# A change to a kernel

A Trainium2 kernel in Tile. Each change is traced through the code before it is run; then its result is given, and at the end why.

## The inputs

From the reference program:

~~~python
D_MODEL = 1024
BATCH = 1
SEQ = 256
DEPTH = 2
N_META = 16
GRID_W = 64
HEAD_DIM = 64
EPS = 1e-6
SSD_HEADS = 4
SSD_HEAD_DIM = 64
SSD_INNER = SSD_HEADS * SSD_HEAD_DIM
SSD_GROUPS = 2
SSD_STATE = 128
SSD_CONV = 5
SSD_CHUNK = 128
SSD_CONV_DIM = SSD_INNER + 2 * SSD_GROUPS * SSD_STATE
GLA_HEADS = 4
GLA_DK = 32
GLA_DV = 64
GLA_KEY = GLA_HEADS * GLA_DK
GLA_VAL = GLA_HEADS * GLA_DV
GLA_GATE_RANK = 16
GLA_GATE_NORM = 16.0
GLA_CHUNK = 64
SWA_Q_HEADS = 4
SWA_KV_HEADS = 2
WINDOW = 128
ATT_BLOCK = 128
G2_Q_HEADS = 4
G2_KV_HEADS = 2
ROPE_THETA = 10000.0
REL_BUCKETS = 32
REL_MAX_DIST = 128
MIX_WIDTH = SSD_INNER + GLA_VAL + SWA_Q_HEADS * HEAD_DIM + G2_Q_HEADS * HEAD_DIM
FFN_DENSE = 2816
N_EXPERTS = 8
TOP_K = 2
FFN_EXPERT = 3584
IN_WIDTH = sum(IN_SIZES)
kernel_name = 'hybrid_parallel_heads_encoder'
~~~

The reference program's inputs, by name, type and shape:

~~~text
x: float32 [1, 256, 1024]
meta_tokens: float32 [16, 1024]
rel_bias: float32 [32, 4]
norm_mix_w: float32 [2, 1024]
norm_ffn_w: float32 [2, 1024]
w_in: float32 [2, 1024, 2856]
ssd_conv_w: float32 [2, 5, 768]
ssd_conv_b: float32 [2, 768]
ssd_dt_bias: float32 [2, 2, 4]
ssd_a_log: float32 [2, 2, 4]
ssd_d: float32 [2, 4]
ssd_norm_w: float32 [2, 256]
gla_gate_w2: float32 [2, 2, 16, 128]
gla_gate_b: float32 [2, 2, 128]
gla_norm_w: float32 [2, 64]
swa_sink: float32 [2, 4]
gqa_q_norm_w: float32 [2, 64]
gqa_k_norm_w: float32 [2, 64]
w_out: float32 [2, 1024, 1024]
ffn_w_gate: float32 [1, 1024, 2816]
ffn_w_up: float32 [1, 1024, 2816]
ffn_w_down: float32 [1, 2816, 1024]
moe_router: float32 [1, 1024, 8]
moe_w_gate: float32 [1, 8, 1024, 3584]
moe_w_up: float32 [1, 8, 1024, 3584]
moe_w_down: float32 [1, 8, 3584, 1024]
final_norm_w: float32 [1024]
~~~

## The kernel

This version passes the check below. Parts that the changes do not touch are left out, as marked.

~~~python
from contextlib import ExitStack
import numpy as np
import concourse.bacc as bacc
import concourse.bass as bass
import concourse.tile as tile
from concourse import bass_utils, mybir
F32 = mybir.dt.float32
F32R = mybir.dt.float32r
I32 = mybir.dt.int32
U32 = mybir.dt.uint32
AF = mybir.ActivationFunctionType
ALU = mybir.AluOpType
AX = mybir.AxisListType
PSUM = bass.MemoryType.PSUM
L = 272
NM = 16
S = 256
D = 1024
DC = 8
IN_W = 2856
# ... lines 21 to 27 stand in the diff
CHUNKS = ((0, 16), (16, 64), (80, 64), (144, 64), (208, 64))
REL0 = 271
RELW = 543
PARW = 136
def _consts():
    p = np.arange(128)
    c, off = [], {}
    def put(name, a):
        a = np.asarray(a, np.float32)
        if a.shape[0] < 128:
            a = np.concatenate([a, np.zeros((128 - a.shape[0], a.shape[1]), np.float32)])
        off[name] = (sum(x.shape[1] for x in c), a.shape[1])
        c.append(a)
    put('id', np.eye(128))
    put('bones', p[:, None] // 64 == np.arange(2)[None])
    put('hsel', p[:, None] // 32 == np.arange(4)[None])
    put('ge', p[None] >= p[:, None])
    put('le', p[None] <= p[:, None])
    put('ge4', np.arange(16)[None] >= (p % 16)[:, None])
    put('le4', np.arange(16)[None] <= (p % 16)[:, None])
    same = p[None] // 64 == p[:, None] // 64
    put('gf', same & (p[None] >= p[:, None]))
    put('gb', same & (p[None] <= p[:, None]))
# ... lines 51 to 60 left out
    t = np.arange(S)
    mp = np.arange(NM) - NM
    row = np.concatenate([mp, t // 64]).astype(np.float32)
    col = np.concatenate([mp, t % 64]).astype(np.float32)
    inv = (np.float32(10000.0) ** (-np.arange(0, 32, 2, dtype=np.float32) / np.float32(32))).astype(np.float32)
    ang = np.concatenate([row[:, None] * inv, col[:, None] * inv], axis=1)
    pr = (p % 64) // 2
    put('rc', np.cos(ang)[:, pr].T)
    put('rs', np.sin(ang)[:, pr].T)
    mf = np.ones((1, L))
    mb = np.ones((1, L))
# ... lines 72 to 76 left out
    first = np.concatenate(c, axis=1)
    k = np.arange(L)
    m = []
    for q0 in (16, 144):
        rel = k[None] - (q0 + p)[:, None]
        m.append(np.where((np.abs(rel) <= 128) | (k[None] < NM), 0.0, NEG))
    rel = k[None] - (p % 32)[:, None]
    m.append(np.where(np.abs(rel) <= 128, 0.0, NEG))
    masks = np.concatenate(m, axis=1).astype(np.float32)
# ... lines 86 to 91 left out
    oh = (b[None] == np.arange(32)[:, None]).astype(np.float32)
    moe = np.concatenate([np.repeat(1 + np.arange(128)[None], 128, 0), p[None] > p[:, None], np.ones((128, 128)),
                          np.repeat(np.arange(8)[None], 128, 0)], axis=1).astype(np.float32)
    return first, off, masks, oh, moe
def build(tc, A, out, off):
    nc = tc.nc
    ctx = ExitStack()
    V, SC, GP, PE = nc.vector, nc.scalar, nc.gpsimd, nc.tensor
    def mm(o, a, b, start=True, stop=True, skip=False):
        if skip:
            return PE.matmul(o, a, b, start=start, stop=stop, skip_group_check=True)
        return PE.matmul(o, a, b, start=start, stop=stop)
    ps = ctx.enter_context(tc.tile_pool(name='ps', bufs=1, space=PSUM))
    def bank(tag, name, bufs):
        return ps.tile([128, 512], F32, tag=tag, name=name, bufs=bufs)
    pp = lambda n='pp': bank('pp', n, 2)
    mb_ = lambda n='mm': bank('mm', n, 3)
    bm = lambda n='bm': bank('bm', n, 3)
    cg = ctx.enter_context(tc.tile_pool(name='cg', bufs=1))
    lctx = ExitStack()
    hp = ctx.enter_context(tc.tile_pool(name='hp', bufs=1, side='right'))
    hT = hp.tile([128, DC, L], F32, name='hT', tag='hT')
    cp = lctx.enter_context(tc.tile_pool(name='cp', bufs=1, side='right'))
    wa = ctx.enter_context(tc.tile_pool(name='wa', bufs=3))
    dr = ctx.enter_context(tc.tile_pool(name='dr', bufs=1, space=bass.MemoryType.DRAM))
    def wload(pool, src, nk, width):
        t = pool.tile([128, 2048], F32, tag='w', name='w')[:, :nk * width].rearrange('p (k f) -> p k f', k=nk)
        nc.sync.dma_start(t, src.rearrange('(k p) f -> p k f', p=128))
        return t
    def split(hi, lo, src, eng=None):
        a = SC.copy(hi, src)
        return a, (eng or V).tensor_tensor(lo, src, hi.bitcast(F32), op=ALU.subtract)
    def wsplit(pool, w, bufs, size=2048, parts=1, cols=False):
        k, f = w.shape[1], w.shape[2]
        hl = [pool.tile([128, size], F32R, tag=t, name=t, bufs=bufs)[:, :k * f].rearrange('p (k f) -> p k f', k=k)
              for t in ('wh', 'wl')]
        for i in range(parts):
            ks = slice(i * k // parts, (i + 1) * k // parts), slice(0, f)
            if cols:
                ks = slice(0, k), slice(i * f // parts, (i + 1) * f // parts)
            split(*[t[:, ks[0], ks[1]] for t in (*hl, w)])
        return hl
    def mm3(o, a, b, start, stop):
        PE.matmul(o, a[0], b[0], start=start, stop=False)
        PE.matmul(o, a[0], b[1], start=False, stop=False)
        PE.matmul(o, a[1], b[0], start=False, stop=stop)
    ident = cg.tile([128, 128], F32, name='ident')
    cst = cp.tile([128, A['cst'].shape[1] - 128], F32, name='cst')
# ... lines 140 to 144 left out
    par = cp.tile([128, PARW], F32, name='par')
    colsP = par[:, 0:118]
    dtb, acol = par[:8, 118:120], par[:8, 120:122]
    dskip = par[:, 122:126].rearrange('p (j l) -> p j l', j=2)
    sink = par[:, 126:134].rearrange('p (l h) -> p l h', l=2)
    sink4 = par[:, 134:136]
    w2p = cp.tile([64, 2, 2, 128], F32, name='w2p')
    selH = cp.tile([8, 4], F32R, name='selH')
    selP = cp.tile([8, 128], F32R, name='selP')
    ones = cg.tile([128, 128], F32, name='ones')
# ... lines 155 to 161 left out
    def pow_rs(s_, o_, scale, eps):
        V.tensor_scalar(o_, s_, scale, eps, op0=ALU.mult, op1=ALU.add)
        return GP.tensor_tensor(o_, o_, nhalf[:o_.shape[0], :o_.shape[1]], op=ALU.pow)
    UNITS = ((1024, 136), (1800, 128), (1160, 128), (1288, 256), (256, 256), (512, 256), (768, 256), (0, 256),
             (1544, 256), (2344, 256), (2600, 256), (1832, 256), (2088, 256))
    def load_win(l, us):
        if l == 1 or len(us) > 3:
            us = [UNITS[i] for i in ([0, 1, 2, 3, 4, 5, 6, 7, 8, 9, 10, 11, 12], [0, 1, 2, 3, 4, 5, 6, 7, 9, 8, 10, 11, 12])[l]][13 - len(us):]
        return {f0: wload(wa, A['w_in'][l, :, f0:f0 + w], DC, w) for f0, w in us}
    lnexp = 'natural_log_exp_and_others'
    tc.keep_in_program_order(SC.preload_act_table_set(lnexp))
    fctx = ExitStack()
    wx = fctx.enter_context(tc.tile_pool(name='wx', bufs=1, side='right', reuse_waits='tile'))
    sctx = ExitStack()
    st = sctx.enter_context(tc.tile_pool(name='st', bufs=1, side='right', reuse_waits='tile'))
# ... lines 177 to 179 left out
    fb = st.tile([4, RELW], F32, name='fb')
    SP.dma_start(par, A['par'])
    for c in range(0, DC, 2):
        SP.dma_start(hT[:, c:c + 2], A['hT0'][:, c:c + 2])
    SP.dma_start(ident, A['cst'][:, 0:128])
    win = load_win(0, UNITS[:0])
    win.update(load_win(0, UNITS[0:3]))
    GP.dma_start(relb, A['rel_bias'])
    GP.dma_start(oh, A['oh'])
    SP.dma_start(cst, A['cst'][:, 128:])
    SP.dma_start(w2p, A['w2p'])
    win.update(load_win(0, UNITS[3:]))
    V.memset(ones, 1.0)
# ... lines 193 to 196 left out
    def pair_wx(n):
        return wx.tile([128, DC, L], F32R, name=n, tag=n)
    uT = [pair_wx(n) for n in ('uTh', 'uTl')]
    un_ = []
    bs = mb_('stat')
    for c in range(DC):
        un_[:] = [SC.activation(uT[0][:, c, :], hT[:, c, :], AF.Copy, scale=col(c)),
                  V.scalar_tensor_tensor(uT[1][:, c, :], hT[:, c, :], col(c), uT[0][:, c, :].bitcast(F32),
                                         op0=ALU.mult, op1=ALU.subtract)]
        sq = st.tile([128, L], F32, name='sq0', bufs=4)
        GP.tensor_tensor(sq, hT[:, c, :], hT[:, c, :], op=ALU.mult)
        with tc.manual_schedule(engines={mybir.EngineType.PE}):
            for i, (o, n) in enumerate(TOK):
                last = mm(bs[:n, i:i + 1], sq[:, o:o + n], ones[:, 0:1], start=(c == 0 and i == 0), stop=(c == DC - 1), skip=True)
# ... lines 211 to 245 left out
    class Stats:
        def __init__(self, pool, eng):
            self.pool, self.eng = pool, eng
            self.acc = pool.tile([128, L], F32, name='sqa', tag='gq')
        def add(self, src, c):
# ... lines 251 to 253 left out
            sq = self.pool.tile([128, L], F32, name='sq', tag='ca', bufs=2)
# ... lines 255 to 281 left out
    def mixers(l, uT, un, wk, wx, q0, rooted=None):
        rsB = None
        mixT = []
        def put(c, ts, src):
            if not mixT:
                mixT.extend(pair(n, t) if l else wx.tile([128, DC, L], F32R, name=n, tag=t)
# ... lines 288 to 332 left out
        def projv(f0, nblk, dst, bk):
            for i in range(nblk):
# ... lines 335 to 344 left out
                else:
                    for jj, (t0, n) in enumerate(TOK):
                        if 'v' in ('xvdcp', 'dxv')[l]:
                            SC.activation(dst[:n, jj, 128 * i:128 * i + 128], b[:n, 128 * jj:128 * jj + 128], AF.Copy,
                                          scale=rsx[:n, jj:jj + 1])
# ... lines 350 to 364 left out
        dx, dn = (wk.tile([128, L], F32, name=n, tag=n)[:8] for n in ('dx', 'dn'))
# ... lines 366 to 387 left out
        V.tensor_scalar(du, dn, 1.0, None, op0=ALU.add)
# ... lines 389 to 398 left out
        SC.activation(gn, gn, AF.Ln, bias=1.0)
# ... lines 400 to 406 left out
        V.scalar_tensor_tensor(xg, xg, 0.0, gn, op0=ALU.min, op1=ALU.subtract)
# ... lines 408 to 421 left out
        SC.activation(eb, gb, AF.Exp, scale=1.0 / 16)
        last = [SC.activation(en, gb, AF.Exp, scale=-1.0 / 16)]
# ... lines 424 to 426 left out
        def steps():
# ... lines 428 to 476 left out
                    x = wk.tile([128, L + 4], F32, name='gx', tag='xp', bufs=2)[:, :NQ]
                    V.scalar_tensor_tensor(x, b[:, :NQ], 0.5, rsB[:, q0:], op0=ALU.mult, op1=ALU.mult)
                else:
                    x = wk.tile([128, L + 4], F32, name='gx', tag='xp', bufs=2)[:, :NQ]
# ... lines 481 to 507 left out
        def ssd():
# ... lines 509 to 553 left out
            b4 = mb_('cb4')
# ... lines 555 to 646 left out
            sq = zT
# ... lines 648 to 664 left out
        def head_stats(srcs, nh, scales, name, bk, raw=False):
            w = 2 * len(srcs)
            b = bk(name)
            for a, s_ in enumerate(srcs):
                sq = wk.tile([128, L], F32, name='sqm', tag='ca', bufs=2)
# ... lines 670 to 696 left out
        def gla():
# ... lines 698 to 722 left out
            for d in range(2):
                for c in ((0, 1, 2, 3) if d == 0 else (4, 3, 2, 1)):
                    if c == 0:
                        j, p0, n, par = 2, 0, 16, 0
                    else:
                        j, p0, n, par = (c - 1) // 2, 64 * ((c - 1) % 2), 64, (c - 1) % 2
# ... lines 729 to 733 left out
            def stc(d, c):
                par = 0 if c == 0 else (c - 1) % 2
# ... lines 736 to 825 left out
        def attend(j, bk, q2, kf, v, v4, swa, ch):
# ... lines 827 to 830 left out
            if j < 2:
                t0 = TOK[j][0]
                P = wk.tile([128, 4 * L], F32, name='P', tag='P', bufs=3).rearrange('p (h t) -> p h t', h=4)
# ... lines 834 to 886 left out
            P = wk.tile([128, L], F32, name='P4', tag='P4', bufs=1)
# ... lines 888 to 890 left out
            if swa:
                V.tensor_tensor(P, b[:, :L], bias4, op=ALU.add)
                src = P
                V.tensor_reduce(nm, src, axis=AX.X, op=ALU.max)
                V.tensor_scalar(nm, nm, sink4[:, l:l + 1], -1.0, op0=ALU.max, op1=ALU.mult)
            else:
                src = b[:, :L]
# ... lines 898 to 956 left out
                V.scalar_tensor_tensor(qk[:, a, :], qk[:, a, :], col(106 + 2 * i + l), K('rc'), op0=ALU.mult, op1=ALU.mult)
# ... lines 958 to 992 left out
        def rest():
            yield from rest_a()
            yield from rest_s()
# ... lines 996 to 998 left out
        ss = [(int(a[1]), a[0], tg[a[2]]) for a in ('g0b s0b g1b s1p g2p s2p', 'g0p g1b s0p s1b')[l].split() if meta or a[1] < '2']
        together(late((0, 1)[l], ssd), rest(), late(6, gla_gate), late((4, 6)[l], ssd_gate),
                 late(4, gqa), late(12, swa),
                 *[late((12, 8)[l] + (3, 1)[l] * i, stream, *a) for i, a in enumerate(ss)])
        return mixT
    tg = {'m': mb_, 'b': bm, 'p': pp}
    def w_out(l, wk, mixT, q0, done):
        ready = []
        banks = ('mmmmmmmmpbmpbmpb', 'ppppppppmmmmmmmm')[l]
        for kh in range(2):
            for n in range(2):
                w = wload(wa, A['w_out'][l, 512 * kh:512 * kh + 512, 512 * n:512 * n + 512], 4, 512)
                for m2 in range(2):
                    src = w[:, :, 256 * m2:256 * m2 + 256]
                    if l == 1:
                        t = (wf if (4 * kh + 2 * n + m2) % 3 == 2 else wo).tile([128, 2048], F32R, tag='w', name='wx')
                        hl = [t[:, 0:1024], t[:, 1024:2048]]
                    elif (4 * kh + 2 * n + m2) % 3 == 1:
                        hl = [wk.tile([128, 4 * L], F32R, tag=t, name='wx') for t in ('A1', 'A2')]
                    else:
                        t = wo.tile([128, 2048], F32R, tag='w', name='wx')
                        hl = [t[:, 0:1024], t[:, 1024:2048]]
                    hl = [t[:, :1024].rearrange('p (k f) -> p k f', k=4) for t in hl]
                    sp_ = split(hl[0], hl[1], src)
                    m = 4 * n + 2 * m2
                    for mi in range(2):
                        o = tg[banks[m + mi + 8 * kh]]('wo')[:, :L - q0]
                        for p_ in range(2):
                            for k in range(4):
                                a = hl[p_][:, k, 128 * mi:128 * mi + 128]
                                PE.matmul(o, a, mixT[0][:, 4 * kh + k, q0:], start=(p_ == k == 0), stop=(p_ == 1 and k == 3))
                                if p_ == 0:
                                    PE.matmul(o, a, mixT[1][:, 4 * kh + k, q0:], start=False, stop=False)
                        V.tensor_tensor(hT[:, m + mi, q0:], hT[:, m + mi, q0:], o, op=ALU.add)
                    if kh == 1:
                        for mi in range(2):
                            if ready:
                                done(*ready.pop())
                            ready.append((hT[:, m + mi, :], m + mi))
        with tc.high_priority(100) if l == 1 else ExitStack():
            done(*ready.pop())
        return sp_
    up = ctx.enter_context(tc.tile_pool(name='up', bufs=1, reuse_waits='tile'))
    wo = ctx.enter_context(tc.tile_pool(name='wo', bufs=2, reuse_waits='tile'))
    def pair(name, tag):
        return up.tile([128, DC * L], F32R, name=name, tag=tag).rearrange('p (c t) -> p c t', c=DC)
    def raw_split(u, h, m, w0):
        SC.activation(u[0][:, m, :], h, AF.Copy, scale=col(w0 + m))
        return V.scalar_tensor_tensor(u[1][:, m, :], h, col(w0 + m), u[0][:, m, :].bitcast(F32), op0=ALU.mult, op1=ALU.subtract)
    with tc.tile_pool(name='wk0', bufs=1, reuse_waits='tile') as wk:
        mixT = mixers(0, uT, win, wk, wx, 0)
    wf = ctx.enter_context(tc.tile_pool(name='wf', bufs=1, reuse_waits='tile'))
    mp = ctx.enter_context(tc.tile_pool(name='mp', bufs=1, reuse_waits='tile'))
    sj = mp.tile([128, 4], F32, name='sj')
    rj = mp.tile([128, 2], F32, name='rj')
    rt = mp.tile([128, DC, NE], F32, name='rt')
    fwc = mp.tile([128, DC], F32, name='fwc')
    cm = mp.tile([128, 392], F32, name='cm')
    iotaC, gt, all1, iota8 = cm[:, 0:128], cm[:, 128:256], cm[:, 256:384], cm[:, 384:392]
    with tc.tile_pool(name='fw', bufs=1, reuse_waits='tile') as fw, \
            tc.tile_pool(name='wb', bufs=2, reuse_waits='tile') as wb:
        stt = Stats(fw, V)
        uT = [pair(n, n) for n in ('uTh', 'uTl')]
        def stat_split(h, m):
            lo = raw_split(uT, h, m, 16)
            if m < 8 - 3:
                stt.add(h, m)
            elif m < 7:
                left.append((h, m))
            else:
                for a in left + [(h, m)]:
                    with tc.issue_after(lo.ins):
                        stt.add(*a)
        left = []
        w_out(0, wx, mixT, 0, stat_split)
        stt.rs(pp)
        fctx.close()
        fp = fctx.enter_context(tc.tile_pool(name='fp', bufs=1, reuse_waits='tile'))
        fcnt, rsB = [0], None
        def fload(*a):
            fcnt[0] += 1
            return wload({'a': wa, 'b': wb}['aaabb'[(fcnt[0] - 1) % 5]], *a)
        scnt = [0]
        def fsplit(w):
            scnt[0] += 1
            k, f = w.shape[1], w.shape[2]
            if scnt[0] % 3 != 2:
                hl = [fw.tile([128, 2048], F32R, tag='fw', name='fw', bufs=4)[:, :k * f].rearrange('p (k f) -> p k f', k=k)
                      for _ in range(2)]
                split(*hl, w)
# ... lines 1089 to 1091 left out
            for i in range(2):
                t = wo.tile([128, 2048], F32R, tag='w', name='wx')
                t = [t[:, 1024 * p_:1024 * p_ + k * f].rearrange('p (k f) -> p k f', k=k) for p_ in range(2)]
                split(*t, w[:, k * i:k * i + k])
                for p_ in range(2):
                    hl[p_].extend(t[p_][:, kk] for kk in range(k))
            return hl
        ff = [fp.tile([128, 22, L], F32R, name=n) for n in ('ffh', 'ffl')]
        for f0 in range(0, FFN, 256):
            ug = fload(A['ffn_w_gate'][0, :, f0:f0 + 256], DC, 256)
            uu = fload(A['ffn_w_up'][0, :, f0:f0 + 256], DC, 256)
            gh, uh = fsplit(ug), fsplit(uu)
            for i in range(2):
                bg, bu = mb_('g'), bm('u')
                for b, w in ((bg, gh), (bu, uh)):
                    for k in range(DC):
                        mm3(b[:, :L], [a[k][:, 128 * i:128 * i + 128] for a in w], [a[:, k, :] for a in uT],
                            k == 0, k == DC - 1)
                if rsB is None:
                    rsB = rs_rows(mp, pp)
                sg = fp.tile([128, L], F32, name='sg', tag='sg', bufs=2)
                V.tensor_tensor(sg, bg[:, :L], rsB, op=ALU.mult)
                SC.activation(sg, sg, AF.Silu)
                V.tensor_tensor(sg, sg, bu[:, :L], op=ALU.mult)
                split(ff[0][:, f0 // 128 + i, :], ff[1][:, f0 // 128 + i, :], sg)
        SP.dma_start(rt, A['moe_router'][0].rearrange('(k p) e -> p k e', p=128))
        SP.dma_start(cm, A['moec'])
        V.tensor_copy(fwc, colsP[:, 110:118])
        V.tensor_tensor(rt, rt, fwc[:, :, None].to_broadcast([128, DC, NE]), op=ALU.mult)
        stt = Stats(fw, V)
        uT = [pair(n, n) for n in ('uTh', 'uTl')]
        for m2 in range(4):
            b = [(mb_, bm, pp)[m2 % 3]('dn') for _ in range(2)]
            for k0, nk in ((0, 8), (8, 8), (16, 6)):
                w = fsplit(fload(A['ffn_w_down'][0, 128 * k0:128 * (k0 + nk), 256 * m2:256 * m2 + 256], nk, 256))
                for mi in range(2):
                    for k in range(nk):
                        mm3(b[mi][:, :L], [a[k][:, 128 * mi:128 * mi + 128] for a in w],
                            [a[:, k0 + k, :] for a in ff], k0 + k == 0, k0 + k == 21)
            for mi in range(2):
                m = 2 * m2 + mi
                t = fp.tile([128, L], F32, name='sg', tag='sg', bufs=2)
                V.tensor_tensor(t, b[mi][:, :L], rsB, op=ALU.mult)
                V.tensor_tensor(hT[:, m, :], hT[:, m, :], t, op=ALU.add)
                stt.add(hT[:, m, :], m)
                raw_split(uT, hT[:, m, :], m, 8)
        rooted = stt.rs()
        fctx.close()
    win = load_win(1, UNITS)
    lgp = []
    sp = ctx.enter_context(tc.tile_pool(name='sp', bufs=1, reuse_waits='tile'))
    with tc.tile_pool(name='wk1', bufs=1, reuse_waits='tile') as wk:
        mixT = mixers(1, uT, win, wk, wk, 16, rooted)
    def stat_logit(h, m):
        if not lgp:
            lgp.append(bm('lg'))
        with tc.manual_schedule(engines={mybir.EngineType.PE}):
            for j in range(2):
                t0 = TOK[j][0]
                mm(lgp[0][:, NE * j:NE * j + NE], h[:, t0:t0 + 128], rt[:, m, :], start=(m == 0 and j == 0),
                   stop=(m == DC - 1), skip=True)
        n, c = m // 4, m % 4
        if c == 0:
            hrb.extend(bm('hr') for _ in range(2))
        for j in range(2):
            t0 = TOK[j][0]
# ... lines 1158 to 1164 stand in the diff
            del hrb[:]
    hrb = []
    lctx.close()
    wb = ctx.enter_context(tc.tile_pool(name='wb2', bufs=4, side='right', reuse_waits='tile'))
    mq = ctx.enter_context(tc.tile_pool(name='mq', bufs=1, reuse_waits='tile'))
# ... lines 1170 to 1176 stand in the diff
    gat = mq.tile([128, 2, NE], F32, name='gat')
    rk = mq.tile([128, 2, NE], F32, name='rk')
    mxi = mq.tile([128, 1], I32, name='mxi')
    lg = mq.tile([128, 2, NE], F32, name='lg')
    v8 = mq.tile([128, 2, 8], F32, name='v8')
    i8 = mq.tile([128, 2, 8], U32, name='i8')
    f8 = mq.tile([128, 2, 8], F32, name='f8')
    ohs = mq.tile([128, 2, 2, NE], F32, name='ohs')
    sel = mq.tile([128, 2, NE], F32, name='sel')
    gg = mq.tile([128, 2, 2], F32, name='gg')
    mx = mq.tile([128, 1], F32, name='mx')
    rx = mq.tile([128, 2], F32, name='rx')
    V.tensor_tensor(rx, sj[:, 0::2], sj[:, 1::2], op=ALU.add)
    rstd_rows(rx, rx)
    V.tensor_copy(lg, lgp[0][:, :2 * NE].rearrange('p (j e) -> p j e', j=2))
    for j in range(2):
        V.max(v8[:, j], lg[:, j])
        V.max_index(i8[:, j], v8[:, j], lg[:, j])
    V.tensor_copy(f8, i8)
    V.tensor_tensor(ohs, iota8[:, None, None, :].to_broadcast([128, 2, 2, NE]),
                    f8[:, :, 0:2, None].to_broadcast([128, 2, 2, NE]), op=ALU.is_equal)
    V.tensor_tensor(sel, ohs[:, :, 0], ohs[:, :, 1], op=ALU.add)
    b1, b2 = mb_('rk'), mb_('cnt')
    with tc.manual_schedule(engines={mybir.EngineType.PE}):
        mm(b1[:, :NE], gt, sel[:, 0])
        mm(b1[:, NE:2 * NE], gt, sel[:, 1], stop=False)
        mm(b1[:, NE:2 * NE], all1, sel[:, 0], start=False)
    V.scalar_tensor_tensor(rk, b1[:, :2 * NE].rearrange('p (j e) -> p j e', j=2), 1.0, sel, op0=ALU.add, op1=ALU.mult)
    mm(b2[:, :NE], all1, sel[:, 0], stop=False)
# ... lines 1206 to 1352 stand in the diff
            SC.activation(gg[:, j, 1:2], gg[:, j, 1:2], AF.Exp, scale=rx[:, j:j + 1])
        V.tensor_scalar(gg[:, :, 0:1], gg[:, :, 1:2], 1.0, None, op0=ALU.add)
        V.reciprocal(gg[:, :, 0:1], gg[:, :, 0:1])
        V.tensor_tensor(gg[:, :, 1:2], gg[:, :, 1:2], gg[:, :, 0:1], op=ALU.mult)
        for j in range(2):
            V.tensor_scalar(gat[:, j], ohs[:, j, 0], gg[:, j, 0:1], None, op0=ALU.mult)
# ... lines 1359 to 1385 stand in the diff
            sgs[i] = act(*bgu)
    def final(fin, res):
        for n in range(2):
# ... lines 1389 to 1395 stand in the diff
        rstd_rows(rj, rj)
        for j in range(2):
            for n in range(2):
                fs = slice(512 * n, 512 * n + 512)
                if (j, n) == (0, 1):
                    SC.activation(res[:, j, fs], res[:, j, fs], AF.Copy, scale=rj[:, j:j + 1])
                else:
# ... lines 1403 to 1442 stand in the diff
            g('ssd_conv_b').reshape(12, 128), g('ssd_norm_w').reshape(4, 128), g('gla_gate_b').reshape(4, 128),
            np.tile(g('gla_norm_w'), (1, 2)), np.tile(g('gqa_q_norm_w'), (1, 2)), np.tile(g('gqa_k_norm_w'), (1, 2)),
            g('norm_ffn_w')[1].reshape(8, 128)]
    par = np.zeros((128, PARW), np.float32)
    par[:, 0:118] = np.concatenate(rows, axis=0).T
    par[:8, 118:120] = g('ssd_dt_bias').reshape(2, 8).T
    par[:8, 120:122] = g('ssd_a_log').reshape(2, 8).T
    par[:, 122:126] = np.repeat(g('ssd_d').reshape(2, 2, 2).transpose(2, 1, 0), 64, axis=0).reshape(128, 4)
    par[:, 126:134] = np.broadcast_to(g('swa_sink').reshape(1, 8), (128, 8))
    par[:, 134:136] = np.repeat(g('swa_sink').T, 32, axis=0)
    w2p = np.zeros((4, 16, 2, 2, 128), np.float32)
# ... lines 1454 to 1460 stand in the diff
    laid = _laid(lambda n: np.asarray(inputs[n]))
    arrays.update({n: np.ascontiguousarray(a) for n, a in laid.items()}, cst=first, masks=masks, oh=oh, moec=moe)
    nc = bacc.Bacc("TRN2", target_bir_lowering=False, num_devices=1)
    A = {n: nc.dram_tensor(f"in_{n}", a.shape, mybir.dt.from_np(a.dtype), kind="ExternalInput").ap()
         for n, a in arrays.items()}
    out = nc.dram_tensor("out", (1, S, D), F32, kind="ExternalOutput").ap()
    with tile.TileContext(nc, schedule_with_timeline_sim=True) as tc:
        build(tc, A, out, off)
    r = bass_utils.run_bass_kernel_spmd(nc, [{f"in_{n}": a for n, a in arrays.items()}], core_ids=[0])
    return r.results[0]["out"]
~~~

## The check

Each version is built for the chip and then run in the instruction-level simulator with its race detector on. The run must end, and the outputs must be finite and agree with the reference within bounds. A version can fail by a data race, a semaphore race, a deadlock, NaN or inf, wrong values, a read of memory that it has not written, or a refusal by the build. The simulator fills memory that was never written with NaN and refuses most reads of bytes that still belong to an earlier tile. Tile gives a tile its slot at its first write; tiles of one tag take their slots in the order in which the code first writes them, while other ready work may be reordered; a deadlock over slots is found when the kernel is built.

## Change 1, to the kernel above

~~~diff
--- before.py
+++ after.py
@@ -21,7 +21,8 @@
 FFN = 2816
 NE = 8
 FE = 3584
-C = 128
+C = 96
+CA = 64
 EPS = 1e-6
 NEG = -1.0e30
 TOK = ((16, 128), (144, 128), (0, 16))
@@ -1158,7 +1159,7 @@
             PE.transpose(hrb[j][:, 128 * c:128 * c + 128], h[:, t0:t0 + 128], ident)
         if c == 3:
             for j in range(2):
-                jk = ep.tile([128, 512], F32, name='jk', tag='esg', bufs=2)
+                jk = ep.tile([128, 512], F32, name='jk', tag='jk', bufs=2)
                 SC.activation(jk, hrb[j], AF.Square, accum_out=sj[:, 2 * j + n:2 * j + n + 1])
             for j in range(2):
                 SC.copy(hr[:, j, 512 * n:512 * n + 512], hrb[j])
@@ -1170,7 +1171,7 @@
     ep = ctx.enter_context(tc.tile_pool(name='ep', bufs=1, reuse_waits='tile'))
     hq = ctx.enter_context(tc.tile_pool(name='hq', bufs=1, reuse_waits='tile'))
     hr = hq.tile([128, 2, D], F32, name='hr')
-    after = w_out(1, None, mixT, 16, stat_logit)
+    w_out(1, None, mixT, 16, stat_logit)
     def rstd_rows(r, ss):
         V.tensor_scalar(r, ss, 1.0 / D, EPS, op0=ALU.mult, op1=ALU.add)
         GP.tensor_tensor(r, r, nhalf[:, :2], op=ALU.pow)
@@ -1206,147 +1207,176 @@
     mm(b2[:, :NE], all1, sel[:, 1], start=False)
     V.tensor_reduce(mx, b2[:, :NE], axis=AX.X, op=ALU.max)
     V.tensor_copy(mxi, mx)
-    cnt, wdma = [0, 0], []
-    wc = ctx.enter_context(tc.tile_pool(name='wc', bufs=1, reuse_waits='tile'))
-    slots = {'a': wa, 'b': wb, 'c': wc, 'o': wo, 'f': wf}
+    cnti = mq.tile([128, NE], I32, name='cnti')
+    V.tensor_copy(cnti, b2[:, :NE])
+    cnt, wdma = [0], []
+    wc = ctx.enter_context(tc.tile_pool(name='wc', bufs=6, reuse_waits='tile'))
+    slots = {'a': wa, 'b': wb, 'c': wc, 'o': wo}
+    wm = A['moe_w']
     nb = FE // 512
-    def eslot(k, src, nk, w):
+    def eslot(k, src, nk):
         if k in 'uU':
             t = up.tile([128, DC * L], F32, name='w', tag='uTl' if k == 'u' else 'uTh')
         elif k == 'h':
             t = hp.tile([128, DC * L], F32, name='w', tag='hT')
-        elif k == 'x':
-            t = ep.tile([128, 2 * DC * C], F32, name='w', tag='xe', bufs=2)
         else:
             t = slots[k].tile([128, 2048], F32, name='w', tag='w')
-        t = t[:, :nk * w].rearrange('p (k f) -> p k f', k=nk)
-        wdma.append(nc.sync.dma_start(t, src.rearrange('(k p) f -> p k f', p=128)))
+        t = t[:, :2048].rearrange('p (k f) -> p k f', k=nk)
+        wdma.append(nc.sync.dma_start(t, src.rearrange('p (k f) -> p k f', k=nk)))
         return t
-    def eload(src, nk, w):
+    def eload(src, nk):
+        if early:
+            return early.pop(0)
         cnt[0] += 1
-        if early:
-            t = early.pop(0)
-        else:
-            cnt[1] += 1
-            t = eslot(order[(cnt[1] - 1) % len(order)], src, nk, w)
-        if cnt[0] <= 3:
-            with tc.issue_after(after[0].ins), tc.issue_after(after[1].ins):
-                return wsplit(ep, t, 3, parts=2)
-        return wsplit(ep, t, 3, parts=2 if cnt[0] > NE * nb * 6 - 4 else 1,
-                      cols=cnt[0] > NE * nb * 6 - 2)
-    def gu_units(w3, fb):
-        return [(w[512 * kh:512 * kh + 512, 512 * fb:512 * fb + 512], 4, 512) for w in w3[:2] for kh in range(2)]
-    def dn_units(wd, fb):
-        return [(wd[512 * fb + 256 * ih:512 * fb + 256 * ih + 256, :], 2, D) for ih in range(2)]
-    w3 = [A[n][0] for n in ('moe_w_gate', 'moe_w_up', 'moe_w_down')]
-    first, order = 'bbxbbcaaafoouUh', 'bbbbcaaaoouU'
+        return eslot(order[(cnt[0] - 1) % len(order)], src, nk)
+    def gu_units(w, fb):
+        return [(w[fb, u], 4) for u in range(4)]
+    def dn_units(w, fb):
+        return [(w[fb, u], 2) for u in (4, 5)]
+    first, order = 'bbbbccccccaaaoouUh', 'bbbbccccccaaaoouU'
     def ahead(slots_, i):
         us = []
         for j in range(i, i + 4):
             e, fb = steps[j]
-            us += gu_units((w3[0][e], w3[1][e]), fb) + (dn_units(w3[2][steps[j - 1][0]], steps[j - 1][1]) if j > i else [])
+            us += gu_units(wm[e], fb) + (dn_units(wm[steps[j - 1][0]], steps[j - 1][1]) if j > i else [])
         return [eslot(k, *u) for k, u in zip(slots_, us)]
     steps = [(e, fb) for e in range(NE) for fb in range(nb)]
     early = ahead(first, 0)
     acc = hp.tile([128, DC * L], F32, name='acc', tag='hT')[:, :2 * D].rearrange('p (j f) -> p j f', j=2)
     grs = []
+    zero = ep.tile([128, 128], F32, name='zero')
+    V.memset(zero, 0.0)
+    def more(n, body, *empty):
+        if n is None:
+            return body()
+        with tc.If(n > CA) as c:
+            body()
+        if empty:
+            with c.Else():
+                for o, w in empty:
+                    mm(o.rearrange('p (a c) -> p a c', c=128), zero, ones[:, None, :].to_broadcast([128, w // 128, 128]), skip=True)
     def select(rcol, gcol, rj):
-        G = sp.tile([128, L], F32, name='G', tag='sq', bufs=2)[:, :2 * C].rearrange('p (j c) -> p j c', j=2)
         Gr = ep.tile([128, 2, C], F32, name='Gr')
         for j in range(2):
-            grs[:] = [V.tensor_scalar(Gr[:, j], iotaC, rcol[j], rj[:, j:j + 1], op0=ALU.is_equal, op1=ALU.mult)]
+            grs[:] = [V.tensor_scalar(Gr[:, j], iotaC[:, :C], rcol[j], rj[:, j:j + 1], op0=ALU.is_equal, op1=ALU.mult)]
+        Gz = ep.tile([128, 2, 3, CA], F32, name='Gz')
+        G4 = ep.tile([128, 2, 4, 32], F32, name='G4')
+        V.memset(Gz, 0.0)
         for j in range(2):
-            V.tensor_scalar(G[:, j], iotaC, rcol[j], None, op0=ALU.is_equal)
-        return G, gcol, Gr
-    def turn(G, gcol, _):
+            V.tensor_scalar(Gz[:, j, 1], iotaC[:, :CA], rcol[j], None, op0=ALU.is_equal)
+            V.tensor_scalar(G4[:, j], iotaC[:, None, CA:C].to_broadcast([128, 4, 32]), rcol[j], None, op0=ALU.is_equal)
+        return Gz.rearrange('p j a c -> p j (a c)'), G4.rearrange('p j a c -> p j (a c)'), gcol, Gr
+    def turn(Gz, G4, gcol, _):
         b = pp('gT')
         for j in range(2):
-            PE.transpose(b[:, 128 * j:128 * j + 128], G[:, j], ident)
-        GT = ep.tile([128, 2, 128], F32R, name='GT', tag='GT', bufs=2)
-        V.tensor_copy(GT, b[:, :256].rearrange('p (j t) -> p j t', j=2))
+            for n in range(2):
+                o = 128 * (2 * j + n)
+                PE.transpose(b[:, o:o + 128], Gz[:, j, CA - CA * n:CA - CA * n + 128], ident)
+        GT = ep.tile([128, 4, 128], F32R, name='GT', tag='GT', bufs=2)
+        V.tensor_copy(GT, b.rearrange('p (j t) -> p j t', j=4))
+        b = pp('gT4')
+        for j in range(2):
+            PE.transpose(b[:, 128 * j:128 * j + 128], G4[:, j], ident)
+        GT4 = ep.tile([128, 2, 128], F32R, name='GT4', tag='GT4', bufs=2)
+        V.tensor_copy(GT4, b[:, :256].rearrange('p (j t) -> p j t', j=2))
         b = pp('gc')
-        for j in range(2):
-            mm(b[:, 0:1], G[:, j], gcol[j], start=(j == 0), stop=(j == 1))
-        gc = ep.tile([128, 1], F32, name='gc', tag='gc', bufs=2)
-        V.tensor_copy(gc, b[:, 0:1])
-        return GT, gc
+        with tc.manual_schedule(engines={mybir.EngineType.PE}):
+            for j in range(2):
+                for s_ in range(2):
+                    mm(b[64 * s_:64 * s_ + 64, 0:1], Gz[:, j, CA:2 * CA], gcol[j], start=(j == 0), stop=(j == 1), skip=True)
+            for j in range(2):
+                mm(b[:, 1:2], G4[:, j], gcol[j], start=False, stop=(j == 1), skip=True)
+        gc = ep.tile([128, 2], F32, name='gc', tag='gc', bufs=2)
+        V.tensor_copy(gc, b[:, 0:2])
+        return GT, GT4, gc
     def pick(xe, Gr, k4, bk=pp, after=None):
         b = bk('xe')
         with tc.issue_after(after.ins) if after else ExitStack(), tc.manual_schedule(engines={mybir.EngineType.PE}):
             for kk in range(4):
                 k = 4 * k4 + kk
                 for j in range(2):
-                    last = mm(b[:, 128 * kk:128 * kk + 128], hr[:, j, 128 * k:128 * k + 128], Gr[:, j],
+                    last = mm(b[:, C * kk:C * kk + C], hr[:, j, 128 * k:128 * k + 128], Gr[:, j],
                               start=(j == 0), stop=(j == 1))
-        t = ep.tile([128, 512], F32, name='xt', tag='esg', bufs=2).rearrange('p (k c) -> p k c', k=4)
-        V.tensor_tensor(t, b.rearrange('p (k c) -> p k c', k=4),
+        V.tensor_tensor(xe[:, 4 * k4:4 * k4 + 4, :], b[:, :4 * C].rearrange('p (k c) -> p k c', k=4),
                         fwc[:, 4 * k4:4 * k4 + 4, None].to_broadcast([128, 4, C]), op=ALU.mult)
-        split(xe[0][:, 4 * k4:4 * k4 + 4, :], xe[1][:, 4 * k4:4 * k4 + 4, :], t)
         return last
     def new_xe():
-        t = ep.tile([128, 2 * DC * C], F32R, name='xe', tag='xe', bufs=2)
-        return [t[:, a:a + DC * C].rearrange('p (k c) -> p k c', k=DC) for a in (0, DC * C)]
-    def gate_up(xe, wg, wu, fb, between=None):
-        bg, bu = mb_('eg'), bm('eu')
-        us = gu_units((wg, wu), fb)
-        for b in (bg, bu):
-            for kh in range(2):
-                w = eload(*us.pop(0))
+        return ep.tile([128, DC, C], F32, name='xe', tag='xe', bufs=2)
+    def gate_up(xe, w_, fb, n, between=None):
+        b, b4 = mb_('gu'), mb_('gx')
+        ws = []
+        for u, unit in enumerate(gu_units(w_, fb)):
+            ws.append(eload(*unit))
+            p_, kh = u // 2, u % 2
+            for kk in range(4):
+                k = 4 * kh + kk
+                for s_ in range(2):
+                    mm(b[64 * s_:64 * s_ + 64, 256 * p_:256 * p_ + 256], xe[:, k, 0:CA], ws[u][:, kk, 256 * s_:256 * s_ + 256],
+                       start=(u == 0 and kk == 0), stop=(k == DC - 1), skip=True)
+            if u == 1 and between:
+                between()
+        def rest():
+            for u in range(4):
+                p_, kh = u // 2, u % 2
                 for kk in range(4):
                     k = 4 * kh + kk
-                    PE.matmul(b, xe[0][:, k, :], w[0][:, kk, :], start=(k == 0), stop=False)
-                    PE.matmul(b, xe[1][:, k, :], w[0][:, kk, :], start=False, stop=False)
-                for kk in range(4):
-                    k = 4 * kh + kk
-                    PE.matmul(b, xe[0][:, k, :], w[1][:, kk, :], start=False, stop=(k == DC - 1))
-            if b is bg and between:
-                between()
-        return bg, bu
-    def act(bg, bu):
-        sg = ep.tile([128, 512], F32, name='esg', tag='esg', bufs=2)
-        SC.activation(sg, bg, AF.Silu)
-        V.tensor_tensor(sg, sg, bu, op=ALU.mult)
-        return sg
-    def turn_sg(sg):
+                    for q in range(4):
+                        mm(b4[32 * q:32 * q + 32, 128 * p_:128 * p_ + 128], xe[:, k, CA:C], ws[u][:, kk, 128 * q:128 * q + 128],
+                           start=(u == 0 and kk == 0), stop=(k == DC - 1), skip=True)
+        more(n, rest, (b4[:, :256], 256))
+        return b, b4
+    def act(b, b4):
+        sg = ep.tile([128, 256], F32, name='esg', tag='esg', bufs=2)
+        s4 = ep.tile([128, 128], F32, name='es4', tag='es4', bufs=2)
+        for t, b_, w in ((sg, b, 256), (s4, b4, 128)):
+            SC.activation(t, b_[:, :w], AF.Silu)
+            V.tensor_tensor(t, t, b_[:, w:2 * w], op=ALU.mult)
+        return sg, s4
+    def turn_sg(sg, s4):
         b = pp('ehT')
-        for i in range(4):
+        for i in range(2):
             PE.transpose(b[:, 128 * i:128 * i + 128], sg[:, 128 * i:128 * i + 128], ident)
-        eh = [ep.tile([128, 4, C], F32R, name=n, tag=n, bufs=2) for n in ('ehh', 'ehl')]
-        split(eh[0], eh[1], b.rearrange('p (i c) -> p i c', i=4))
+        PE.transpose(b[:, 256:384], s4, ident)
+        eh = ep.tile([128, 384], F32, name='eh', tag='eh', bufs=2)
+        SC.copy(eh, b[:, :384])
         return eh
-    def dload(wd, fb):
-        return [eload(*u) for u in dn_units(wd, fb)]
-    def down(dn, eh, ws, fb):
-        last = fb == nb - 1
-        for ih in range(2):
-            w = ws[ih]
-            for ns in (((0,), (1,)) if last else ((0, 1),)):
-                for ii in range(2):
-                    i = 2 * ih + ii
-                    for p_ in range(2):
-                        for n in ns:
-                            o = w[p_][:, ii, 512 * n:512 * n + 512]
-                            PE.matmul(dn[n], eh[0][:, i, :], o, start=(fb == 0 and i == 0 and p_ == 0),
-                                      stop=(last and i == 3 and p_ == 1))
-                            if p_ == 0:
-                                PE.matmul(dn[n], eh[1][:, i, :], o, start=False, stop=False)
+    def down(dn, eh, w_, fb, n):
+        ws = [eload(*u) for u in dn_units(w_, fb)]
+        for c in range(4):
+            o = 128 * (c % 2) + 64 * (c // 2)
+            for s_ in range(2):
+                mm(dn[0][64 * s_:64 * s_ + 64, :], eh[:, o:o + 64], ws[c // 2][:, c % 2, 512 * s_:512 * s_ + 512],
+                   start=(fb == 0 and c == 0), stop=(fb == nb - 1 and c == 3), skip=True)
+        def rest():
+            for i in range(2):
+                for c in range(4):
+                    mm(dn[1 + i][32 * c:32 * c + 32, :], eh[:, 256 + 32 * c:288 + 32 * c],
+                       ws[c // 2][:, c % 2, 512 * i:512 * i + 512], start=(fb == 0), stop=(fb == nb - 1), skip=True)
+        more(n, rest, *([(d, 512) for d in dn[1:]] if fb == nb - 1 else []))
     def gated(dn, gc):
-        t = wf.tile([128, 2048], F32R, tag='w', name='oe')
-        oe = [t[:, a:a + 1024].rearrange('p (n f) -> p n f', n=2) for a in (0, 1024)]
-        for n in range(2):
-            SC.activation(oe[0][:, n], dn[n], AF.Copy, scale=gc)
-            V.scalar_tensor_tensor(oe[1][:, n], dn[n], gc, oe[0][:, n].bitcast(F32), op0=ALU.mult, op1=ALU.subtract)
-        return oe
-    def scatter(oe, GT, to, fro):
-        for n in range(2):
+        oe = ep.tile([128, 2, 512], F32R, name='oe')
+        t = wf.tile([128, 2048], F32R, tag='w', name='oe4')
+        oe4 = [t[:, a:a + 1024].rearrange('p (n f) -> p n f', n=2) for a in (0, 1024)]
+        for hi, lo, d, g in ((oe[:, 0], oe[:, 1], dn[0], gc[:, 0:1]), (oe4[0][:, 0], oe4[1][:, 0], dn[1], gc[:, 1:2]),
+                             (oe4[0][:, 1], oe4[1][:, 1], dn[2], gc[:, 1:2])):
+            SC.activation(hi, d, AF.Copy, scale=g)
+            V.scalar_tensor_tensor(lo, d, g, hi.bitcast(F32), op0=ALU.mult, op1=ALU.subtract)
+        return oe, oe4
+    def scatter(oe, oe4, GT, GT4, n, to, fro):
+        for i in range(2):
             for j in range(2):
                 b = pp('sct')
-                for i in range(2):
-                    mm(b, GT[:, j], oe[i][:, n], start=(i == 0), stop=(i == 1))
-                V.tensor_tensor(to[:, j, 512 * n:512 * n + 512], fro[:, j, 512 * n:512 * n + 512], b, op=ALU.add)
+                for p_ in range(2):
+                    mm(b, GT[:, 2 * j + i], oe[:, p_], start=(p_ == 0), stop=(p_ == 1))
+                def rest():
+                    for p_ in range(2):
+                        mm(b, GT4[:, j], oe4[p_][:, i], start=False, stop=(p_ == 1), skip=True)
+                more(n, rest)
+                V.tensor_tensor(to[:, j, 512 * i:512 * i + 512], fro[:, j, 512 * i:512 * i + 512], b, op=ALU.add)
     sel_of = lambda e: select([rk[:, j, e:e + 1] for j in range(2)], [gat[:, j, e:e + 1] for j in range(2)], rx)
-    S_, T_, X_, dn, oes, sgs = {0: sel_of(0)}, {}, {0: new_xe()}, {}, {}, {}
-    pick(X_[0], S_[0][2], 1, mb_, pick(X_[0], S_[0][2], 0, mb_))
+    banks = lambda: [bm('dn') for _ in range(3)]
+    S_, T_, X_, dn, oes, sgs, nr = {0: sel_of(0)}, {}, {0: new_xe()}, {}, {}, {}, {}
+    pick(X_[0], S_[0][3], 1, mb_, pick(X_[0], S_[0][3], 0, mb_))
     with tc.issue_after(grs[0].ins):
         V.tensor_tensor(gg[:, :, 1:2], v8[:, :, 1:2], v8[:, :, 0:1], op=ALU.subtract)
         for j in range(2):
@@ -1359,27 +1389,28 @@
             V.scalar_tensor_tensor(gat[:, j], ohs[:, j, 1], gg[:, j, 1:2], gat[:, j], op0=ALU.mult, op1=ALU.add)
     def finish(i, eh):
         e, fb = steps[i]
-        ws = dload(w3[2][e], fb)
         if fb == 0:
-            dn[e] = [mb_('dn'), bm('dn')]
-        down(dn[e], eh, ws, fb)
+            dn[e] = banks()
+        down(dn[e], eh, wm[e], fb, nr[e])
+        if fb == nb - 1 and e < NE - 1:
+            oes[e] = gated(dn.pop(e), T_[e][2])
     for i, (e, fb) in enumerate(steps):
         ehs = []
+        if fb == 0:
+            nr[e] = nc.values_load(cnti[0:1, e:e + 1], engines=[mybir.EngineType.PE], min_val=0, max_val=S)
         def between():
             if i > 0:
-                ehs.append(turn_sg(sgs.pop(i - 1)))
+                ehs.append(turn_sg(*sgs.pop(i - 1)))
             if fb == 0:
                 T_[e] = turn(*S_[e])
-            if fb == 1 and e > 0:
-                oes[e - 1] = gated(dn.pop(e - 1), T_[e - 1][1])
             if fb == 2 and e > 0:
-                scatter(oes.pop(e - 1), T_.pop(e - 1)[0], acc, hr if e == 1 else acc)
+                scatter(*oes.pop(e - 1), *T_.pop(e - 1)[:2], nr[e - 1], acc, hr if e == 1 else acc)
             if fb == 3 and e + 1 < NE:
                 S_[e + 1] = sel_of(e + 1)
                 X_[e + 1] = new_xe()
             if fb in (4, 5) and e + 1 < NE:
-                pick(X_[e + 1], S_[e + 1][2], fb - 4)
-        bgu = gate_up(X_[e], w3[0][e], w3[1][e], fb, between)
+                pick(X_[e + 1], S_[e + 1][3], fb - 4)
+        bgu = gate_up(X_[e], wm[e], fb, nr[e], between)
         if ehs:
             finish(i - 1, ehs[0])
         with tc.high_priority(200) if i == len(steps) - 1 else ExitStack():
@@ -1389,7 +1420,7 @@
             fs = slice(512 * n, 512 * n + 512)
             for j in range(2):
                 h = acc[:, j, fs]
-                jk = ep.tile([128, 512], F32, name='jk', tag='esg', bufs=2)
+                jk = ep.tile([128, 512], F32, name='jk', tag='jk', bufs=2)
                 SC.activation(jk, h, AF.Square, accum_out=sj[:, 2 * j + n:2 * j + n + 1])
                 (GP if j in [1] else V).tensor_tensor(res[:, j, fs], h, fin[:, fs], op=ALU.mult)
         V.tensor_tensor(rj, sj[:, 0::2], sj[:, 1::2], op=ALU.add)
@@ -1403,40 +1434,40 @@
                     V.tensor_scalar(res[:, j, fs], res[:, j, fs], rj[:, j:j + 1], None, op0=ALU.mult)
             nc.sync.dma_start(out[0, 128 * j:128 * j + 128, :], res[:, j])
     with tc.high_priority(200):
-        eh = turn_sg(sgs.pop(i))
-    fin = ep.tile([128, 2 * DC * C], F32, name='fin', tag='xe', bufs=2)[:, :D]
+        eh = turn_sg(*sgs.pop(i))
+    fin = ep.tile([128, D], F32, name='fin', tag='fin')
     finish(i, eh)
     with tc.issue_after(wdma[-1].ins):
         SP.dma_start(fin, A['final_norm_w'][None, :].to_broadcast([128, D]))
-    scatter(gated(dn[NE - 1], T_[NE - 1][1]), T_[NE - 1][0], acc, acc)
+    scatter(*gated(dn[NE - 1], T_[NE - 1][2]), *T_[NE - 1][:2], nr[NE - 1], acc, acc)
     res = up.tile([128, DC * L], F32, name='res', tag='uTl')[:, :2 * D].rearrange('p (j f) -> p j f', j=2)
     final(fin, res)
     most = nc.values_load(mxi[0:1, 0:1], min_val=0, max_val=S)
     with tc.If(most > C):
         rk2 = ep.tile([128, 2, NE], F32, name='rk2')
-        V.tensor_scalar(rk2, rk, -float(C), None, op0=ALU.add)
+        V.tensor_copy(rk2, rk)
         order = 'abab'
-        with tc.For_i(0, NE, 1) as e:
-            rc = ep.tile([128, 2, 2], F32, name='rc')
-            V.tensor_copy(rc[:, 0, :], rk2[:, :, bass.ds(e, 1)].rearrange('p j o -> p (j o)'))
-            V.tensor_copy(rc[:, 1, :], gat[:, :, bass.ds(e, 1)].rearrange('p j o -> p (j o)'))
-            w = [A[n][0, bass.ds(e, 1)].rearrange('o k f -> (o k) f') for n in ('moe_w_gate', 'moe_w_up', 'moe_w_down')]
-            G, gcol, Gr = select([rc[:, 0, j:j + 1] for j in range(2)], [rc[:, 1, j:j + 1] for j in range(2)], rx)
-            GT, gc = turn(G, gcol, Gr)
-            xe = new_xe()
-            for k4 in range(2):
-                pick(xe, Gr, k4)
-            do = [mb_('dn'), bm('dn')]
-            for fb in range(nb):
-                sg = act(*gate_up(xe, w[0], w[1], fb))
-                down(do, turn_sg(sg), dload(w[2], fb), fb)
-            scatter(gated(do, gc), GT, acc, acc)
-        fin = ep.tile([128, 2 * DC * C], F32, name='fin', tag='xe', bufs=2)[:, :D]
+        for _ in range((S - 1) // C):
+            V.tensor_scalar(rk2, rk2, -float(C), None, op0=ALU.add)
+            with tc.For_i(0, NE, 1) as e:
+                rc = ep.tile([128, 2, 2], F32, name='rc')
+                V.tensor_copy(rc[:, 0, :], rk2[:, :, bass.ds(e, 1)].rearrange('p j o -> p (j o)'))
+                V.tensor_copy(rc[:, 1, :], gat[:, :, bass.ds(e, 1)].rearrange('p j o -> p (j o)'))
+                w = wm[bass.ds(e, 1)].rearrange('o b u p f -> (o b) u p f')
+                sl = select([rc[:, 0, j:j + 1] for j in range(2)], [rc[:, 1, j:j + 1] for j in range(2)], rx)
+                GT, GT4, gc = turn(*sl)
+                xe = new_xe()
+                for k4 in range(2):
+                    pick(xe, sl[3], k4)
+                do = banks()
+                for fb in range(nb):
+                    down(do, turn_sg(*act(*gate_up(xe, w, fb, None))), w, fb, None)
+                scatter(*gated(do, gc), GT, GT4, None, acc, acc)
+        fin = ep.tile([128, D], F32, name='fin', tag='fin')
         GP.dma_start(fin, A['final_norm_w'][None, :].to_broadcast([128, D]))
         final(fin, res)
     ctx.close()
-_INS = ['rel_bias', 'w_in', 'w_out', 'ffn_w_gate', 'ffn_w_up', 'ffn_w_down', 'moe_router',
-        'moe_w_gate', 'moe_w_up', 'moe_w_down', 'final_norm_w']
+_INS = ['rel_bias', 'w_in', 'w_out', 'ffn_w_gate', 'ffn_w_up', 'ffn_w_down', 'moe_router', 'final_norm_w']
 def _laid(g):
     h = np.concatenate([g('meta_tokens'), g('x')[0]], axis=0)
     rows = [g('norm_mix_w').reshape(16, 128), g('norm_ffn_w')[0].reshape(8, 128), g('ssd_conv_w').reshape(60, 128),
@@ -1454,7 +1485,12 @@
     w2p[0, :8, 0, 0] = np.arange(8)[:, None] % 4 == (np.arange(128) // 32)[None]
     for d in range(2):
         w2p[2 + d, :, :, d] = g('gla_gate_w2')[:, d].transpose(1, 0, 2)
-    return {'hT0': h.T.reshape(DC, 128, L).transpose(1, 0, 2), 'par': par, 'w2p': w2p.reshape(64, 2, 2, 128)}
+    nb = FE // 512
+    moe = np.empty((NE, nb, 6, 128, 2048), np.float32)
+    for i, n in enumerate(('moe_w_gate', 'moe_w_up')):
+        moe[:, :, 2 * i:2 * i + 2] = g(n)[0].reshape(NE, 2, 4, 128, nb, 512).transpose(0, 4, 1, 3, 2, 5).reshape(NE, nb, 2, 128, 2048)
+    moe[:, :, 4:6] = g('moe_w_down')[0].reshape(NE, nb, 2, 2, 128, D).transpose(0, 1, 2, 4, 3, 5).reshape(NE, nb, 2, 128, 2048)
+    return {'moe_w': moe, 'hT0': h.T.reshape(DC, 128, L).transpose(1, 0, 2), 'par': par, 'w2p': w2p.reshape(64, 2, 2, 128)}
 def kernel(**inputs):
     first, off, masks, oh, moe = _consts()
     arrays = {n: np.ascontiguousarray(np.asarray(inputs[n])) for n in _INS}
~~~

### Trace

1. Hunks in order.
- `C` 128 to 96; new `CA = 64`.
- `jk` gets its own tag; `after` is dropped.
- New `cnti`; `wc` bufs 1 to 6; slot 'x', 'f' and `wsplit` go; weights come from `moe_w`; longer `first`/`order`.
- `zero`, `more` (If on the count); `select` builds `Gr`, `Gz`, `G4`; `turn` builds `GT`, `GT4`, two-column `gc`.
- `pick` writes fp32 `xe` [128,8,96]; `gate_up` uses two 'mm' banks with column tiles; `down` three 'bm' banks; `gated`, `scatter` follow.
- Main loop: `values_load` per expert on PE; `gated` moves into `finish`.
- Overflow block: two `For_i` passes; `fin` gets its own tag; host layout of `moe_w`.

2. Host layout. Gate [e, kh, kk, p, fb, f] transposed (0,4,1,3,2,5) gives [e, fb, kh, p, kk, f]: unit u = 2·p_+kh, row (kk,f), k=4. `p_, kh = u // 2, u % 2` agrees. Down [e, fb, ih, ii, p, D] becomes [e, fb, ih, p, ii, D]: chunk c = 2·ih+ii, read as `ws[c // 2][:, c % 2]`. Consistent.

3. Rank against the iota. `rk` = (prefix+1)·sel, so 1-based, 0 for unselected. `iotaC` holds 1..128. `Gr` matches 1..96, `Gz[:, j, 1]` matches 1..64, `G4` matches `iotaC[CA:C]` = 65..96. `n > CA` is true exactly when rank 65 exists. Overflow: (255)//96 = 2 passes, covering 97..192 and 193..288; a count is at most 256. Covered.

4. `turn`. Flat `Gz` is [0 ×64 | G ×64 | 0 ×64], zeros from `V.memset(Gz, 0.0)`. n=0 slices 64:192 = [G|0], so `GT[2j]` has slots on partitions 0-63; n=1 slices 0:128 = [0|G], partitions 64-127. `dn[0]` holds D half s_ on partitions 64·s_; `GT[:, 2 * j + i]` picks half i. Right. `GT4` rows are (a, slot), four copies, which sum the four partial chunks in `dn[1+i]`.

5. `gc` written-bits. j=0: s_=0 starts on quadrants 0-1, s_=1 on quadrants 2-3; each clears its own quadrants. j=1 adds. Column 1 has `start=False`: do stale bits make it add? The Trainium skill, PSUM — Partial Sum Buffer, states a start clears the bits of the whole bank on the written quadrants, and a later matmul overwrites where the bit is clear. Both starts together cover all four quadrants, and `manual_schedule` holds the order, so column 1 overwrites then adds.

6. `pick`: groups at columns 0, 96, 192, 288, each closed (j=0,1) before the next start; 384 ≤ 512.

7. `gate_up` main: `start=(u == 0 and kk == 0)` fires for both s_. Gate columns 0:256 accumulate over u=0,1; up columns 256:512 find clear bits at u=2, kk=0 and overwrite. There is no `manual_schedule` here. Could an up matmul pass the start? All write tile `b`, issued in code order on one engine with the same bank; the up weights also load later than unit 0 in the ring. `rest` for `b4` repeats this per quadrant q, inside one If unit.

8. Else branch of `gate_up`: `mm(o, zero, ones...)` with default start, 128 partitions × 256 columns of `b4`; `act` reads `b4[:, :128]` and `[128:256]`, both written. `o` is a [128,2,128] view, contiguous, the moving operand a step-0 broadcast of `ones`; the Trainium skill does not say a step-0 moving operand is refused. silu(0)·0 = 0.

9. `turn_sg`/`down` indices. `sg`[64s+slot, f'] is hidden 256s+f'. Transpose i gives `eh`[f', 128i+64s+slot], chunk c = 2s+i. `o = 128*(c%2) + 64*(c//2)`: c=1→128, c=2→64, c=3→192. Matches. `s4`[32q+slot, f'] is chunk q; `eh[:, 256+32c:288+32c]` matches `ws` chunk c.

10. `dn[1]`, `dn[2]` when count ≤ 64: nothing is written for fb 0..5; at fb 6 the Else writes all 512 columns on 128 partitions with zeros, before `gated` reads them. With count > 64, start at fb 0 per quadrant c, accumulation through fb 6. `gc[:,1]` is then 0 or the gate. No unwritten read on either side.

11. `scatter`: the group stops at p_=1, then `rest` continues with `start=False, skip=True`; the stop flag clears no bits, so it adds. When skipped, `b` is complete already. The `V.tensor_tensor` read follows the If.

12. PSUM slots. 'mm' (3): `b1`, `b2`, two picks, then gu0, gx0, gu1, gx1. gx1 needs gu0 released by `act` of step 0, which precedes in code; gu2 needs gx0, also released there. `b2` is freed by `cnti` and `mx`. 'bm' (3): earlier `lg` + 2 `hr`, freed before `dn[0]`. `finish(7e+6)` runs `gated(dn[e])` in iteration 7e+7; `dn[e+1]` is first written one iteration later. `gated` needs `oe` and the `wf` slot, freed by the previous `scatter` at fb 2 of the same expert. 'pp' (2): each tile is read directly after writing. No cycle.

13. Single-buffer `Gz`, `G4`, `Gr`: written at fb 3 of e, the prior ones last read by `turn` at fb 0 and `pick` at fb 5 of e-1. `GT`/`gc` bufs 2: T_[e-1] dies at fb 2 of e, before T_[e+1].

14. Weight ring. `first` has 18 letters; `ahead` lists gu0, gu1, dn0, gu2, dn1, gu3 = 4+6+6+2 taken. Consumption: gu0; gu1, dn0; gu2, dn1; gu3. Same order, so `early.pop(0)` matches. `order` has 17: b4, c6, a3, o2, u, U, equal to the pool depths. Unit 19 takes 'b', needing unit 1, consumed at step 0. Live need per step is 6 units, far under 17. 'h' holds gu3 unit 1, released after `rest` at fb 3; `acc` (tag 'hT', one slot) is first written in `scatter` at e=1, fb 2, later. Overflow 'abab': four gu units live, a and b two each, within 3 and 4.

15. SBUF. Added: `wc` +40 KiB, `jk` 4, `fin` 4, `oe` 4, `Gz`/`G4`/`GT`/`GT4`/`zero` about 8, `eh` 3. Removed: `wh`/`wl` 48, `xe` 16→6, `ehh`/`ehl` 8, `esg` 4→3, `G` 2. Net about −6 KiB.

16. Legality. fp32 matmul operands with outputs at partitions 0/32/64/96, all K=128, so column tiles only; the Trainium skill, PSUM — Partial Sum Buffer, allows column tiles in one bank and forbids only row tiles. `act` multiplies take one PSUM input. F32R writes by SC and V keep the earlier hi/lo form. The If bodies hold PE instructions only, fitting `engines=[PE]`; whether the builder accepts an If on one engine, and a tile first written in both branches, depends on builder behaviour not printed.

17. Weighing. No index, written-bit, slot or space fault follows from the printed lines. The riskiest access is `gated` reading `dn[1]`, `dn[2]` when an expert has 64 tokens or fewer, closed by `more(n, rest, *([(d, 512) for d in dn[1:]] if fb == nb - 1 else []))`. Remaining risk lies in builder handling of the many If blocks. The forecast is a pass.

Verdict before the run: it passes the check (chance of passing: 66 in 100).

### Result

The version passed the check. It also gave the right result on a Trainium2 chip.

## Why change 1 passed

A near version read memory that it had not written, or went out of bounds:

~~~text
RuntimeError: Attempt to read data for psum tensor gx_7367 (id: 291) accessed memory that's potentially conflicting with
  - gx_7217 (line 107, 
~~~

From that version to this one:

~~~diff
--- before.py
+++ after.py
@@ -1245,6 +1245,15 @@
     acc = hp.tile([128, DC * L], F32, name='acc', tag='hT')[:, :2 * D].rearrange('p (j f) -> p j f', j=2)
     grs = []
-    def more(n):
-        return tc.If(n > CA) if n is not None else ExitStack()
+    zero = ep.tile([128, 128], F32, name='zero')
+    V.memset(zero, 0.0)
+    def more(n, body, *empty):
+        if n is None:
+            return body()
+        with tc.If(n > CA) as c:
+            body()
+        if empty:
+            with c.Else():
+                for o, w in empty:
+                    mm(o.rearrange('p (a c) -> p a c', c=128), zero, ones[:, None, :].to_broadcast([128, w // 128, 128]), skip=True)
     def select(rcol, gcol, rj):
         Gr = ep.tile([128, 2, C], F32, name='Gr')
@@ -1307,5 +1316,5 @@
             if u == 1 and between:
                 between()
-        with more(n):
+        def rest():
             for u in range(4):
                 p_, kh = u // 2, u % 2
@@ -1315,4 +1324,5 @@
                         mm(b4[32 * q:32 * q + 32, 128 * p_:128 * p_ + 128], xe[:, k, CA:C], ws[u][:, kk, 128 * q:128 * q + 128],
                            start=(u == 0 and kk == 0), stop=(k == DC - 1), skip=True)
+        more(n, rest, (b4[:, :256], 256))
         return b, b4
     def act(b, b4):
@@ -1338,9 +1348,10 @@
                 mm(dn[0][64 * s_:64 * s_ + 64, :], eh[:, o:o + 64], ws[c // 2][:, c % 2, 512 * s_:512 * s_ + 512],
                    start=(fb == 0 and c == 0), stop=(fb == nb - 1 and c == 3), skip=True)
-        with more(n):
+        def rest():
             for i in range(2):
                 for c in range(4):
                     mm(dn[1 + i][32 * c:32 * c + 32, :], eh[:, 256 + 32 * c:288 + 32 * c],
                        ws[c // 2][:, c % 2, 512 * i:512 * i + 512], start=(fb == 0), stop=(fb == nb - 1), skip=True)
+        more(n, rest, *([(d, 512) for d in dn[1:]] if fb == nb - 1 else []))
     def gated(dn, gc):
         oe = ep.tile([128, 2, 512], F32R, name='oe')
@@ -1358,7 +1369,8 @@
                 for p_ in range(2):
                     mm(b, GT[:, 2 * j + i], oe[:, p_], start=(p_ == 0), stop=(p_ == 1))
-                with more(n):
+                def rest():
                     for p_ in range(2):
                         mm(b, GT4[:, j], oe4[p_][:, i], start=False, stop=(p_ == 1), skip=True)
+                more(n, rest)
                 V.tensor_tensor(to[:, j, 512 * i:512 * i + 512], fro[:, j, 512 * i:512 * i + 512], b, op=ALU.add)
     sel_of = lambda e: select([rk[:, j, e:e + 1] for j in range(2)], [gat[:, j, e:e + 1] for j in range(2)], rx)
~~~

The weak place is PSUM tile `b4` (name 'gx') in `gate_up`. In the main loop the matmuls of its `rest` run only under `tc.If(n > CA)`, while `act` always reads `b_[:, :w]` and `b_[:, w:2 * w]`, columns 0:256 of `b4`. For an expert with at most 64 tokens nothing real is written there.

`more(n, rest, (b4[:, :256], 256))` closes this. Its `c.Else()` runs `mm(o..., zero, ones...)` over those 256 columns on all 128 partitions, so one branch always writes the tile.

The near version had `with more(n):` and no Else. Its message refuses a read of `gx_7367` whose bytes conflict with the earlier tile `gx_7217`. The reading instruction is not named; it is likely the `AF.Silu` activation in `act`. The rule comes from the check and the message: most reads of bytes still belonging to an earlier tile are refused.

`down` has the same exposure. `gated` reads `dn[1]` and `dn[2]`, which the Else fills with 512 zero columns each at `fb == nb - 1`. No run shows that failure.

By the code, these zeros never reach the output. `s4` feeds only `eh[:, 256:384]`, which only the `rest` matmuls of `down` read, and `oe4` feeds only the `GT4` matmuls; both sets of matmuls are skipped under the same condition. The near version on a chip: not run.

The trace in hindsight. Steps 8 and 10 decided it by finding the Else writer for each tile written only under the If. Step 17 ranked `dn[1]` and `dn[2]` riskiest, whereas the near version failed on `b4`, which step 8 had closed.

Step 7 needed no `manual_schedule` in `gate_up`: the matmuls on `b` write the same bank of one tile, and there two TensorE instructions get queue order. Step 15 counted `G` as freed space, which is right if no left-out line takes a tile from pool `sp`.

The build and the correct result on the chip settle the open doubts for this kernel and these inputs: the builder accepts the step-0 moving operand (step 8) and the PE-only If with a tile first written in both branches (step 16).

To carry over. When a change moves the only matmuls that write a PSUM tile under `tc.If`, list every read of that tile outside the If and find a write on the skipped path, such as an Else write or one before the If, that covers the same partitions and columns. Do this even when the values read are discarded later, because the simulator refuses the read itself.
